# A change to a kernel

A Trainium2 kernel in Tile for eight cores. Each change is traced through the code before it is run; then its result is given, and at the end why.

## The inputs

From the reference program:

~~~python
D_MODEL = 2048
BATCH = 1
SEQ = 256
DEPTH = 2
N_MIXERS = 2
N_HEADS = 16
HEAD_DIM = D_MODEL // N_HEADS
ATTN_WIDTH = N_HEADS * HEAD_DIM
MOBA_BLOCK = 256
MOBA_TOPK = 3
Q_CHUNK = 8
ROPE_THETA = 10000.0
CONV_WIDTH = D_MODEL
CONV_K = 31
RMS_EPS = 1e-6
LN_EPS = 1e-5
NEG = -1e30
N_ATTN_LAYERS = (DEPTH + 1) // 2
N_CONV_LAYERS = DEPTH // 2
kernel_name = "hybrid_moba_conformer_sandwich"
_drawn_inputs = setup_float32
def setup_float32(seed: int = 0) -> dict:
    key = jax.random.key(0)
    ks = jax.random.split(key, 16)
    f32 = jnp.float32
    nrm = lambda k, shape, scale: jax.random.normal(k, shape, f32) * scale
    return {
        "x": nrm(ks[0], (BATCH, SEQ, D_MODEL), 1.0),
        "pre_norm_g": 1.0 + nrm(ks[1], (DEPTH, D_MODEL), 0.05),
        "post_norm_g": 1.0 + nrm(ks[2], (DEPTH, D_MODEL), 0.05),
        "attn_w_in": nrm(ks[3], (N_ATTN_LAYERS, D_MODEL, 4 * ATTN_WIDTH), D_MODEL ** -0.5),
        "attn_w_out": nrm(ks[4], (N_ATTN_LAYERS, ATTN_WIDTH, D_MODEL), ATTN_WIDTH ** -0.5),
        "conv_w_in": nrm(ks[5], (N_CONV_LAYERS, D_MODEL, 3 * CONV_WIDTH), D_MODEL ** -0.5),
        "conv_b_in": nrm(ks[6], (N_CONV_LAYERS, 2 * CONV_WIDTH), 0.02),
        "conv_w_dw": nrm(ks[7], (N_CONV_LAYERS, CONV_K, CONV_WIDTH), CONV_K ** -0.5),
        "conv_b_dw": nrm(ks[8], (N_CONV_LAYERS, CONV_WIDTH), 0.02),
        "conv_ln_g": 1.0 + nrm(ks[9], (N_CONV_LAYERS, CONV_WIDTH), 0.05),
        "conv_ln_b": nrm(ks[10], (N_CONV_LAYERS, CONV_WIDTH), 0.02),
        "conv_w_out": nrm(ks[11], (N_CONV_LAYERS, CONV_WIDTH, D_MODEL), CONV_WIDTH ** -0.5),
        "conv_b_out": nrm(ks[12], (N_CONV_LAYERS, D_MODEL), 0.02),
    }
def setup_float32(seed=0):
    import zlib
    import numpy as np
    out = dict(_drawn_inputs(seed))
    spreads = {}
    factors = {'conv_b_in': 4.332, 'conv_ln_b': 4.847}
    for name, (base, spread) in spreads.items():
        noise = np.random.default_rng([zlib.crc32(name.encode()), seed]).standard_normal(out[name].shape)
        drawn = base * np.exp(spread * noise) if base else spread * noise
        out[name] = __import__('jax').numpy.asarray(drawn.astype(out[name].dtype))
    for name, factor in factors.items():
        out[name] = (out[name] * factor).astype(out[name].dtype)
    return out
def setup_inputs():
    return {k: jnp.asarray(v).astype(jnp.bfloat16) for k, v in setup_float32(0).items()}
~~~

## The kernel

This version passes the check below. Lines that stand in the diff are not repeated here, as marked.

~~~python
import math
import ml_dtypes
import numpy as np
import concourse.bass as bass
from concourse import mybir
BF = mybir.dt.bfloat16
F32 = mybir.dt.float32
ACTF = mybir.ActivationFunctionType
ALU = mybir.AluOpType
AX = mybir.AxisListType
# ... lines 11 to 17 stand in the diff
def _tables():
    p = np.arange(128)
    ident = np.eye(128)
    mask = np.where(p[None, :] > p[:, None], -1e30, 0.0)
    perm = np.zeros((128, 128))
    perm[(p + 64) % 128, p] = 1.0
    m32 = 0.5 * (p[:, None] % 32 == np.arange(32)[None, :])
    e0 = np.zeros((128, 32))
    e0[0, :] = 1.0
    inv = 1.0 / (10000.0 ** (np.arange(64) * 2.0 / 128.0))
    ang = np.arange(256)[None, :] * inv[:, None]
    cos = np.concatenate([np.cos(ang), np.cos(ang)], 0)
    sin = np.concatenate([-np.sin(ang), np.sin(ang)], 0)
    b = np.concatenate([ident, mask, perm, m32, e0, cos, sin], 1).astype(ml_dtypes.bfloat16)
    g128 = (p[:, None] % 32 == p[None, :] % 32).astype(np.float32)
    f = np.concatenate([ident, g128, np.ones((128, 128))], 1).astype(np.float32)
    return b, f
def kernel(tc, ins, outs):
    nc = tc.nc
    G = [list(range(8))]
    tb, tf = _tables()
    tabb = nc.inline_tensor(tb, name="tabb")
    tabf = nc.inline_tensor(tf, name="tabf")
    out = outs[0]
    x = ins["x"]
    w0 = ins["attn_w_in"][0].rearrange("(k p) n -> p k n", p=128)
    wo0 = ins["attn_w_out"][0].rearrange("(k p) n -> p k n", p=128)
    w1 = ins["conv_w_in"][0].rearrange("(k p) n -> p k n", p=128)
    wo1 = ins["conv_w_out"][0].rearrange("(k p) n -> p k n", p=128)
# ... lines 47 to 77 stand in the diff
        m32 = cb[:, 384:416]
        e0 = cb[:, 416:448]
        cosT = cb[:, 448:704]
# ... lines 81 to 131 stand in the diff
        nc.vector.memset(eps6[:], 1e-6)
        eps5 = T([128, 1], "eps5", F32)
        nc.vector.memset(eps5[:], 1e-5)
        U = [T([128, 4, 284], f"U{m}") for m in range(2)]
        for m in range(2):
# ... lines 137 to 157 stand in the diff
            for c in range(4):
                tp = P([128, 4, 256], f"t{c % 2}", "tp", BF)
                for k in range(4):
                    for t in range(2):
# ... lines 162 to 176 stand in the diff
                tmp = T(shape, nm, F32)
                nc.scalar.activation(tmp[:], src, ACTF.Ln, bias=eps[0:shape[0], :], scale=1.0 / n)
                nc.scalar.activation(dst, tmp[:], ACTF.Exp, scale=-0.5)
            r0 = T([128, 2], "r0", F32)
            rsqrt(r0[:], ss[:], 2048, eps6, [128, 2], "lnr0")
            r0w = T([128, 2, 128], "r0w", F32)
            nc.vector.tensor_copy(r0w[:], r0[:].unsqueeze(2).broadcast_to([128, 2, 128]))
            r0p = P([128, 256], "m0", "r0p")
            for t in range(2):
                nc.tensor.matmul(r0p[:, t * 128:(t + 1) * 128], r0w[:, t, :], identf, start=True, stop=True)
            r0b = T([128, 256], "r0b", F32)
            nc.vector.tensor_copy(r0b[:], r0p[:])
            pq = [P([128, 2, 256], "a0", "pq"), P([128, 2, 256], "a1", "pk")]
            for k in range(16):
                for i in range(2):
                    for h in range(2):
# ... lines 193 to 210 stand in the diff
                raw = T([128, 2, 256], f"qraw{i}")
                nc.vector.tensor_tensor(raw[:], pq[i][:], bc2(r0b[:]), ALU.mult)
                sw = P([128, 2, 256], f"m{i}", "sw")
                nc.tensor.matmul(
                    sw[:].rearrange("p a b -> p (a b)"), perm, raw[:].rearrange("p a b -> p (a b)"),
                    start=True, stop=True)
                ra = T([128, 2, 256], f"ra{i}")
                nc.vector.tensor_tensor(ra[:], raw[:], bc2(cosT), ALU.mult)
                rb = T([128, 2, 256], f"rb{i}")
                nc.vector.tensor_tensor(rb[:], sw[:], bc2(sinT), ALU.mult)
                rr = T([128, 2, 256], f"rr{i}")
                nc.vector.tensor_tensor(rr[:], ra[:], rb[:], ALU.add)
                qk.append(rr)
            qr, kr = qk
            Pt = []
            for qt in range(2):
                n = 128 * (qt + 1)
                S = P([128, 2, n], f"t{qt}", f"S{qt}")
                for h in range(2):
                    nc.tensor.matmul(
                        S[:, h, :], qr[:, h, qt * 128:(qt + 1) * 128], kr[:, h, 0:n],
                        start=(h == 0), stop=False, skip_group_check=True)
                    nc.tensor.matmul(
                        S[:, h, qt * 128:(qt + 1) * 128], ident, maskU,
                        start=False, stop=True, skip_group_check=True)
                mx = T([128, 2], f"mx{qt}", F32)
                nc.vector.tensor_reduce(mx[:], S[:], AX.X, ALU.max)
                nm = T([128, 2], f"nm{qt}", F32)
                nc.vector.tensor_scalar(nm[:], mx[:], -scale, None, ALU.mult)
                pe_ = T([128, 2, n], f"pe{qt}")
                sm = T([128, 2], f"sm{qt}", F32)
                for h in range(2):
                    nc.scalar.activation(
                        pe_[:, h, :], S[:, h, :], ACTF.Exp, bias=nm[:, h:h + 1], scale=scale,
                        accum_out=sm[:, h:h + 1])
                rs = T([128, 2], f"rs{qt}", F32)
                nc.vector.reciprocal(rs[:], sm[:])
                pn = T([128, 2, n], f"pn{qt}")
# ... lines 249 to 385 stand in the diff
                    for j in range(4):
                        nc.tensor.matmul(
                            pcv[32 * j:32 * j + 32, :], Wc[:, (c * 4 + j) * 8 + q, :],
# ... lines 389 to 461 stand in the diff
                out=out[0, :, 512 * j:512 * j + 512].rearrange("(r t) c -> t r c", r=8),
                in_=fin[32 * j:32 * j + 32, :, :])
~~~

## The check

Each version is built for the chip and then run in the instruction-level simulator with its race detector on. The run must end, and the outputs must be finite and agree with the reference within bounds. A version can fail by a data race, a semaphore race, a deadlock, NaN or inf, wrong values, a read of memory that it has not written, or a refusal by the build. The simulator fills memory that was never written with NaN and refuses most reads of bytes that still belong to an earlier tile. Tile gives a tile its slot at its first write; tiles of one tag take their slots in the order in which the code first writes them, while other ready work may be reordered; a deadlock over slots is found when the kernel is built.

## Change 1, to the kernel above

~~~diff
--- before.py
+++ after.py
@@ -11,7 +11,7 @@
 ALLC = ("core_a", "core_b", "hbm")
 def input_shard_spec():
     return {
-        "attn_w_out": (None, None, ALLC),
+        "attn_w_out": (None, ALLC, None),
         "conv_w_dw": (None, None, ALLC),
         "conv_b_dw": (None, ALLC),
     }
@@ -47,31 +47,30 @@
     scale = 128.0 ** -0.5
     pid = nc.sync.partition_id()
     pida = nc.scalar.partition_id()
-    pidv = nc.vector.partition_id()
+    pidp = nc.gpsimd.partition_id()
     with tc.sbuf_pool(name="sb", bufs=1) as sb, tc.psum_pool(name="ps", bufs=1) as pp:
         def T(shape, name, dt=BF, tag=None):
             return sb.tile(shape, dt, name=name, tag=tag or name)
         def P(shape, tag, name, dt=F32):
             return pp.tile(shape, dt, name=name, tag=tag)
-        xin = T([128, 2, 2048], "xin", tag="xin")
+        xin = T([128, 2, 2048], "xin")
+        xo = T([32, 2048], "xo")
         cb = T([128, 960], "cb")
         cf = T([128, 384], "cf", F32)
-        vs = T([72, 128], "vs")
+        vs = T([84, 128], "vs")
         W0 = T([128, 16, 4, 256], "W0")
-        WO0 = T([128, 16, 256], "WO0")
+        WO0 = T([128, 2, 2048], "WO0")
         W1 = T([128, 16, 3, 256], "W1")
         WO1b = T([128, 8, 2048], "WO1b")
         gfin = T([128, 512], "gfin")
-        Adw = T([64, 128], "Adw")
-        oz0 = T([128, 8, 256], "oz0")
-        oz1 = T([128, 8, 256], "oz1")
-        yr = T([128, 2, 8, 256], "yr")
-        yr0 = yr[:, 0, :, :]
-        yr1 = yr[:, 1, :, :]
-        fin = yr[:].rearrange("p a b c -> p (a b c)").rearrange("p (r f) -> p r f", r=8)
-        st8 = T([8, 256], "st8", F32)
-        s2all = T([1, 8, 32], "s2all", F32)
-        RX = T([128, 8, 4, 32], "RX")
+        Aq = T([8, 4, 256], "Aq")
+        RYf = T([128, 4, 8, 128], "RYf")
+        RY = [RYf[:, i, :, :] for i in range(4)]
+        fin = RYf[:].rearrange("p a b c -> p (a b c)").rearrange("p (r f) -> p r f", r=8)
+        XA = [T([128, 8, 256], f"XA{i}") for i in range(2)]
+        r2all = T([128, 8, 32], "r2all", F32)
+        RU = T([128, 8, 64], "RU")
+        RZ = T([128, 8, 64], "RZ")
         ident = cb[:, 0:128]
         maskU = cb[:, 128:256]
         perm = cb[:, 256:384]
@@ -81,51 +80,51 @@
         sinT = cb[:, 704:960]
         identf = cf[:, 0:128]
         g128 = cf[:, 128:256]
-        onesf = cf[:, 256:384]
         xv = x[0].rearrange("(t p) c -> p t c", p=128)
-        for c in range(4):
+        kp = lambda ap: ap.rearrange("(k p) -> k p", p=128)
+        def ldx(c):
             nc.sync.dma_start(out=xin[:, :, c * 512:(c + 1) * 512], in_=xv[:, :, c * 512:(c + 1) * 512])
+        def ldw0(i, c, n):
+            nc.sync.dma_start(
+                out=W0[:, n * c:n * c + n, i, :], in_=w0[:, n * c:n * c + n, bass.ds(pid * 256 + 2048 * i, 256)])
         nc.scalar.dma_start(out=cb[:], in_=tabb[:, :])
-        kp = lambda ap: ap.rearrange("(k p) -> k p", p=128)
-        nc.scalar.dma_start(out=vs[0:32, :], in_=ins["pre_norm_g"][:, :].rearrange("l (k p) -> (l k) p", p=128))
-        for c in range(4):
-            nc.sync.dma_start(
-                out=W0[:, 4 * c:4 * c + 4, 0, :], in_=w0[:, 4 * c:4 * c + 4, bass.ds(pid * 256, 256)])
-            nc.sync.dma_start(
-                out=W0[:, 4 * c:4 * c + 4, 1, :], in_=w0[:, 4 * c:4 * c + 4, bass.ds(pid * 256 + 2048, 256)])
+        nc.gpsimd.dma_start(out=vs[0:32, :], in_=ins["pre_norm_g"][:, :].rearrange("l (k p) -> (l k) p", p=128))
+        ldx(0)
+        ldx(1)
+        ldw0(0, 0, 4)
+        ldw0(1, 0, 4)
+        ldx(2)
+        ldx(3)
+        for c in range(1, 4):
+            ldw0(0, c, 4)
+            ldw0(1, c, 4)
+        nc.gpsimd.dma_start(out=vs[32:48, :], in_=kp(ins["conv_ln_g"][0]))
+        nc.gpsimd.dma_start(out=vs[48:64, :], in_=kp(ins["conv_ln_b"][0]))
+        nc.gpsimd.dma_start(out=vs[64:80, :], in_=kp(ins["post_norm_g"][0]))
+        nc.gpsimd.dma_start(out=vs[80:82, :], in_=kp(ins["conv_b_dw"][0]))
+        vs2 = T([4, 128], "vs2")
+        for i in range(2):
+            nc.gpsimd.dma_start(
+                out=vs2[2 * i:2 * i + 2, :], in_=kp(ins["conv_b_in"][0])[bass.ds(pidp * 2 + 16 * i, 2), :])
         nc.scalar.dma_start(out=cf[:], in_=tabf[:, :])
-        nc.scalar.dma_start(out=vs[32:48, :], in_=kp(ins["conv_ln_g"][0]))
-        nc.scalar.dma_start(out=vs[48:64, :], in_=kp(ins["conv_ln_b"][0]))
-        nc.scalar.dma_start(out=vs[64:66, :], in_=kp(ins["post_norm_g"][0])[bass.ds(pida * 2, 2), :])
-        nc.scalar.dma_start(out=vs[66:68, :], in_=kp(ins["conv_b_in"][0])[bass.ds(pida * 2, 2), :])
-        nc.scalar.dma_start(out=vs[68:70, :], in_=kp(ins["conv_b_in"][0])[bass.ds(pida * 2 + 16, 2), :])
-        nc.scalar.dma_start(out=vs[70:72, :], in_=kp(ins["conv_b_dw"][0]))
-        for i in (2, 3):
+        nc.scalar.dma_start(out=xo[:], in_=x[0, bass.ds(pida * 32, 32), :])
+        nc.gpsimd.memset(Aq[:], 0.0)
+        wd = ins["conv_w_dw"][0]
+        nc.gpsimd.dma_start(out=Aq[0:7, :, :], in_=wd[0:28, :].rearrange("(q s) c -> q s c", s=4))
+        nc.gpsimd.dma_start(out=Aq[7:8, 0:3, :], in_=wd[28:31, :].unsqueeze(0))
+        for i in (3, 2):
             for c in range(2):
-                nc.sync.dma_start(
-                    out=W0[:, 8 * c:8 * c + 8, i, :],
-                    in_=w0[:, 8 * c:8 * c + 8, bass.ds(pid * 256 + 2048 * i, 256)])
+                ldw0(i, c, 8)
         nc.sync.dma_start(out=WO0[:], in_=wo0)
         for c in range(4):
             for i in range(3):
                 nc.sync.dma_start(
                     out=W1[:, 4 * c:4 * c + 4, i, :],
                     in_=w1[:, 4 * c:4 * c + 4, bass.ds(pid * 256 + 2048 * i, 256)])
-        nc.gpsimd.memset(Adw[:], 0.0)
-        wd = ins["conv_w_dw"][0]
-        for j in range(8):
-            nc.gpsimd.dma_start(
-                out=Adw[8 * j:8 * j + 7, :].rearrange("q (s c) -> q s c", s=4),
-                in_=wd[0:28, 32 * j:32 * j + 32].rearrange("(q s) c -> q s c", s=4))
-            nc.gpsimd.dma_start(
-                out=Adw[8 * j + 7:8 * j + 8, 0:96].rearrange("q (s c) -> q s c", s=3),
-                in_=wd[28:31, 32 * j:32 * j + 32].unsqueeze(0))
         for j in range(4):
             nc.gpsimd.dma_start(
                 out=gfin[32 * j:32 * j + 32, :],
                 in_=ins["post_norm_g"][1:2, 512 * j:512 * j + 512].broadcast_to([32, 512]))
-        for c in range(4):
-            nc.sync.dma_start(out=WO1b[:, 2 * c:2 * c + 2, :], in_=wo1[:, 8 + 2 * c:10 + 2 * c, :])
         onesb = T([128, 128], "onesb")
         nc.vector.memset(onesb[:], 1.0)
         eps6 = T([128, 1], "eps6", F32)
@@ -137,21 +136,23 @@
             nc.gpsimd.memset(U[m][:], 0.0)
         with tc.collective(
             replica_groups=G,
-            shared_outs=[oz0[:], oz1[:], yr[:], st8[:], s2all[:], RX[:].rearrange("p r a b -> p r (a b)")],
-            sems=8,
+            shared_outs=[t[:] for t in [RYf] + XA + [r2all, RU, RZ]],
+            sems=10,
         ) as cc:
-            def ag(k, dst, src, pat="R p f -> S p R f", acq=None):
-                inc = cc.remote_dma_broadcast_einops(dst, src, remote_sem=cc.sems[k], repeat=pat)
-                cc.wait_inc(cc.sems[k], inc, acquire=[acq if acq is not None else dst])
-            vps = P([128, 72], "m1", "vps", BF)
-            nc.tensor.transpose(vps[:], vs[:], ident[0:72, 0:72])
-            vT = T([128, 72], "vT", F32)
-            nc.vector.tensor_copy(vT[:], vps[:])
-            g0 = lambda k: vT[:, k:k + 1]
-            g1 = lambda k: vT[:, 16 + k:17 + k]
-            bgh = T([128, 2], "bgh", F32)
-            nc.vector.tensor_scalar(bgh[:], vT[:, 68:70], 0.5, None, ALU.mult)
-            xT = T([128, 16, 256], "xT")
+            nsem = iter(range(10))
+            def ag(dst, src, pat="R p f -> S p R f"):
+                sem = cc.sems[next(nsem)]
+                inc = cc.remote_dma_broadcast_einops(dst, src, remote_sem=sem, repeat=pat)
+                cc.wait_inc(sem, inc, acquire=[dst])
+            def a2a(dst, src):
+                sem = cc.sems[next(nsem)]
+                inc = cc.remote_dma_broadcast_einops(dst, src, remote_sem=sem, rearrange="R p S f -> S p R f")
+                cc.wait_inc(sem, inc, acquire=[dst])
+            g0p = P([128, 32], "m1", "g0p", BF)
+            nc.tensor.transpose(g0p[:], vs[0:32, :], ident[0:32, 0:32])
+            gT = T([128, 32], "gT", F32)
+            nc.vector.tensor_copy(gT[:], g0p[:])
+            g1 = lambda k: gT[:, 16 + k:17 + k]
             xg = T([128, 16, 256], "xg")
             ss8 = T([128, 8], "ss8", F32)
             junk = T([128, 512], "junk")
@@ -162,15 +163,22 @@
                         nc.tensor.transpose(
                             tp[:, k, t * 128:(t + 1) * 128],
                             xin[:, t, (4 * c + k) * 128:(4 * c + k + 1) * 128], ident)
-                nc.scalar.copy(xT[:, 4 * c:4 * c + 4, :], tp[:])
-                for k in range(4):
-                    nc.vector.tensor_scalar(
-                        xg[:, 4 * c + k, :], xT[:, 4 * c + k, :], g0(4 * c + k), None, ALU.mult)
+                nc.vector.tensor_tensor(
+                    xg[:, 4 * c:4 * c + 3, :], tp[:, 0:3, :],
+                    gT[:, 4 * c:4 * c + 3].unsqueeze(2).broadcast_to([128, 3, 256]), ALU.mult)
+                nc.scalar.activation(
+                    xg[:, 4 * c + 3, :], tp[:, 3, :], ACTF.Copy, scale=gT[:, 4 * c + 3:4 * c + 4])
             for c in range(4):
                 for t in range(2):
-                    nc.vector.scalar_tensor_tensor(
-                        junk[:], xin[:, t, c * 512:(c + 1) * 512], 1.0, xin[:, t, c * 512:(c + 1) * 512],
-                        ALU.mult, ALU.mult, accum_out=ss8[:, t * 4 + c:t * 4 + c + 1])
+                    if c < 2:
+                        nc.vector.scalar_tensor_tensor(
+                            junk[:], xin[:, t, c * 512:(c + 1) * 512], 1.0, xin[:, t, c * 512:(c + 1) * 512],
+                            ALU.mult, ALU.mult, accum_out=ss8[:, t * 4 + c:t * 4 + c + 1])
+                    else:
+                        junk2 = T([128, 512], "junk2")
+                        nc.scalar.activation(
+                            junk2[:], xin[:, t, c * 512:(c + 1) * 512], ACTF.Square,
+                            accum_out=ss8[:, t * 4 + c:t * 4 + c + 1])
             ss = T([128, 2], "ss", F32)
             nc.vector.tensor_reduce(ss[:], ss8[:].rearrange("p (t c) -> p t c", t=2), AX.X, ALU.add)
             def rsqrt(dst, src, n, eps, shape, nm):
@@ -193,18 +201,6 @@
                         nc.tensor.matmul(
                             pq[i][:, h, :], W0[:, k, i, h * 128:(h + 1) * 128], xg[:, k, :],
                             start=(k == 0 and h == 0), stop=(k == 15), skip_group_check=True)
-            pv = P([128, 2, 256], "a2", "pv")
-            for k in range(16):
-                for t in range(2):
-                    nc.tensor.matmul(
-                        pv[:, t, :], xg[:, k, t * 128:(t + 1) * 128], W0[:, k, 2, :],
-                        start=(k == 0 and t == 0), stop=(k == 15), skip_group_check=True)
-            pz = P([128, 2, 256], "a3", "pz")
-            for k in range(16):
-                for h in range(2):
-                    nc.tensor.matmul(
-                        pz[:, h, :], W0[:, k, 3, h * 128:(h + 1) * 128], xg[:, k, :],
-                        start=(k == 0 and h == 0), stop=(k == 15), skip_group_check=True)
             bc2 = lambda ap: ap.unsqueeze(1).broadcast_to([128, 2, 256])
             qk = []
             for i in range(2):
@@ -249,137 +245,186 @@
                 for h in range(2):
                     nc.vector.tensor_scalar(pn[:, h, :], pe_[:, h, :], rs[:, h:h + 1], None, ALU.mult)
                 Pt.append(pn)
-            vv = T([128, 2, 256], "vv")
-            for t in range(2):
-                nc.scalar.activation(vv[:, t, :], pv[:, t, :], ACTF.Copy, scale=r0[:, t:t + 1])
+            pts = []
+            for h in range(2):
+                ptp = P([128, 3, 128], f"m{h}", "ptp", BF)
+                nc.tensor.transpose(ptp[:, 0, :], Pt[0][:, h, :], ident)
+                nc.tensor.transpose(ptp[:, 1, :], Pt[1][:, h, 0:128], ident)
+                nc.tensor.transpose(ptp[:, 2, :], Pt[1][:, h, 128:256], ident)
+                pt_ = T([128, 3, 128], f"pts{h}")
+                nc.vector.tensor_copy(pt_[:], ptp[:])
+                pts.append(pt_)
+            pz = P([128, 2, 256], "a3", "pz")
+            for k in range(16):
+                for h in range(2):
+                    nc.tensor.matmul(
+                        pz[:, h, :], W0[:, k, 3, h * 128:(h + 1) * 128], xg[:, k, :],
+                        start=(k == 0 and h == 0), stop=(k == 15), skip_group_check=True)
             zr = T([128, 2, 256], "zr")
             nc.vector.scalar_tensor_tensor(zr[:], pz[:], 0.5, bc2(r0b[:]), ALU.mult, ALU.mult)
             zt = T([128, 2, 256], "zt")
             nc.scalar.activation(zt[:], zr[:], ACTF.Tanh)
             sz0 = T([128, 2, 256], "sz0")
             nc.vector.scalar_tensor_tensor(sz0[:], zt[:], 1.0, zr[:], ALU.add, ALU.mult)
-            ozr = [oz0, oz1]
+            pv = P([128, 2, 256], "a2", "pv")
+            for k in range(16):
+                for t in range(2):
+                    nc.tensor.matmul(
+                        pv[:, t, :], xg[:, k, t * 128:(t + 1) * 128], W0[:, k, 2, :],
+                        start=(k == 0 and t == 0), stop=(k == 15), skip_group_check=True)
+            vv = T([128, 2, 256], "vv")
+            for t in range(2):
+                nc.scalar.activation(vv[:, t, :], pv[:, t, :], ACTF.Copy, scale=r0[:, t:t + 1])
+            oz = []
             for h in range(2):
-                ptp = P([128, 3, 128], f"m{h}", "ptp", BF)
-                nc.tensor.transpose(ptp[:, 0, :], Pt[0][:, h, :], ident)
-                nc.tensor.transpose(ptp[:, 1, :], Pt[1][:, h, 0:128], ident)
-                nc.tensor.transpose(ptp[:, 2, :], Pt[1][:, h, 128:256], ident)
-                pts = T([128, 3, 128], f"pts{h}")
-                nc.vector.tensor_copy(pts[:], ptp[:])
                 O = P([128, 256], f"a{h}", "O")
                 hs = slice(h * 128, (h + 1) * 128)
-                nc.tensor.matmul(O[:, 0:256], vv[:, 0, hs], pts[:, 0:2, :].rearrange("p a b -> p (a b)"),
+                nc.tensor.matmul(O[:, 0:256], vv[:, 0, hs], pts[h][:, 0:2, :].rearrange("p a b -> p (a b)"),
                                  start=True, stop=False, skip_group_check=True)
-                nc.tensor.matmul(O[:, 128:256], vv[:, 1, hs], pts[:, 2, :],
+                nc.tensor.matmul(O[:, 128:256], vv[:, 1, hs], pts[h][:, 2, :],
                                  start=False, stop=True, skip_group_check=True)
                 ozh = T([128, 256], f"ozh{h}")
                 nc.vector.tensor_tensor(ozh[:], O[:], sz0[:, h, :], ALU.mult)
-                ag(h, ozr[h][:], ozh[:])
+                oz.append(ozh)
             WO1a = T([128, 8, 2048], "WO1a", tag="W0")
-            for c in range(4):
-                nc.sync.dma_start(out=WO1a[:, 2 * c:2 * c + 2, :], in_=wo1[:, 2 * c:2 * c + 2, :])
-            for k in range(16):
-                wk = W1[:, k, :, :].rearrange("p a b -> p (a b)")
-                if k % 8 < 5:
-                    nc.vector.tensor_scalar(wk, wk, g1(k), None, ALU.mult)
-                else:
-                    nc.scalar.activation(wk, wk, ACTF.Copy, scale=g1(k))
-            py = [P([128, 256], f"t{m}", "py") for m in range(2)]
-            for h in range(2):
-                for m in range(2):
-                    for R in range(8):
-                        nc.tensor.matmul(
-                            py[m][:], WO0[:, 2 * R + h, m * 128:(m + 1) * 128], ozr[h][:, R, :],
-                            start=(h == 0 and R == 0), stop=(h == 1 and R == 7))
-            ysq = T([128, 2, 256], "ysq")
-            ygp = T([128, 2, 256], "ygp")
-            pst = P([1, 256], "m0", "pst")
-            yrr = [yr0, yr1]
-            for m in range(2):
-                nc.scalar.activation(ysq[:, m, :], py[m][:], ACTF.Square)
-                nc.vector.tensor_scalar(ygp[:, m, :], py[m][:], vT[:, 64 + m:65 + m], None, ALU.mult)
-                nc.tensor.matmul(pst[:], onesb[:, 0:1], ysq[:, m, :], start=(m == 0), stop=(m == 1))
-                if m == 0:
-                    ag(2, yr0, ygp[:, 0, :])
-            strow = T([1, 256], "strow", F32)
-            nc.vector.tensor_copy(strow[:], pst[:])
-            ag(4, st8[:], strow[:], pat="R p f -> S (R p) f")
-            ag(3, yr1, ygp[:, 1, :])
-            r1p = P([128, 256], "m1", "r1p")
-            nc.tensor.matmul(r1p[:], onesf[0:8, :], st8[:], start=True, stop=True)
-            r1b = T([128, 256], "r1b")
-            rsqrt(r1b[:], r1p[:], 2048, eps6, [128, 256], "lnr1")
-            hn = T([128, 8, 2, 256], "hn", tag="xg")
-            xTv = xT[:].rearrange("p (r m) t -> p r m t", m=2)
-            tmpy = T([128, 8, 2, 256], "tmpy", tag="xin")
-            bo = T([128, 2048], "bo", tag="WO0")
-            nc.gpsimd.memset(bo[:], 0.0)
-            nc.gpsimd.dma_start(out=bo[0:1, :], in_=ins["conv_b_out"][:, :])
-            for m in range(2):
-                for rr_ in range(0, 8, 2):
-                    nc.vector.tensor_tensor(
-                        tmpy[:, rr_:rr_ + 2, m, :], yrr[m][:, rr_:rr_ + 2, :], bc2(r1b[:]), ALU.mult)
-                    nc.vector.tensor_tensor(
-                        hn[:, rr_:rr_ + 2, m, :], tmpy[:, rr_:rr_ + 2, m, :], xTv[:, rr_:rr_ + 2, m, :], ALU.add)
-            korder = [(R, m) for m in range(2) for R in range(8)]
-            pag = [P([128, 2, 256], "a0", "pag0"), P([128, 2, 256], "a1", "pag1")]
-            for c in range(2):
-                for n_, (R, m) in enumerate(korder):
-                    for i in range(2):
-                        nc.tensor.matmul(
-                            pag[c][:, i, :], W1[:, 2 * R + m, i, c * 128:(c + 1) * 128], hn[:, R, m, :],
-                            start=(n_ == 0 and i == 0), stop=(n_ == 15), skip_group_check=True)
-            pz1 = P([128, 2, 256], "a2", "pz1")
-            for n_, (R, m) in enumerate(korder):
-                for c in range(2):
-                    nc.tensor.matmul(
-                        pz1[:, c, :], W1[:, 2 * R + m, 2, c * 128:(c + 1) * 128], hn[:, R, m, :],
-                        start=(n_ == 0 and c == 0), stop=(n_ == 15), skip_group_check=True)
-            hown = T([128, 16, 32], "hown")
-            nc.vector.tensor_copy(
-                hown[:], hn[:].rearrange("p r m t -> p (r m) t")[:, :, bass.ds(pidv * 32, 32)])
-            X1 = P([128, 512], "a3", "X1")
-            for j in range(4):
-                for c in range(4):
-                    nc.tensor.matmul(
-                        X1[32 * j:32 * j + 32, c * 128:(c + 1) * 128], hown[:, 4 * j + c, :], ident,
-                        start=(c == 0), stop=(c == 3), skip_group_check=True)
-            x1s = T([128, 512], "x1s", F32)
-            nc.vector.tensor_copy(x1s[:], X1[:])
-            xacc = T([128, 1], "xacc", F32)
-            nc.scalar.activation(junk[:], x1s[:], ACTF.Square, accum_out=xacc[:])
-            s2p = P([1, 32], "m0", "s2p")
-            nc.tensor.matmul(s2p[:], xacc[:], g128[:, 0:32], start=True, stop=True)
-            s2r = T([1, 32], "s2r", F32)
-            nc.vector.tensor_copy(s2r[:], s2p[:])
-            ag(5, s2all[:], s2r[:])
-            r2p = P([128, 256], "m1", "r2p")
-            nc.tensor.matmul(r2p[:], onesf[0:1, :], s2all[:].rearrange("p a b -> p (a b)"), start=True, stop=True)
-            r2b = T([128, 256], "r2b", F32)
-            rsqrt(r2b[:], r2p[:], 2048, eps6, [128, 256], "lnr2")
-            wqp = P([128, 64], "m0", "wqp", BF)
-            nc.tensor.transpose(wqp[:], Adw[:], ident[0:64, 0:64])
+            wo1k = lambda k: WO1b[:, k - 8, :] if k >= 8 else WO1a[:, k, :]
+            def ldwo1(ks, evt):
+                for k in ks:
+                    nc.gpsimd.tensor_copy(wo1k(k)[0:1, 0:1], evt)
+                    nc.sync.dma_start(out=wo1k(k), in_=wo1[:, k, :])
+            bank = 0
+            for ch in range(4):
+                snd = T([128, 8, 4, 32], f"snd{ch % 2}")
+                for half in range(2):
+                    py = P([128, 2, 256], f"a{(2 + bank) % 4}", "py")
+                    bank += 1
+                    for c2 in range(2):
+                        ct = ch * 4 + half * 2 + c2
+                        for h in range(2):
+                            nc.tensor.matmul(
+                                py[:, c2, :], WO0[:, h, ct * 128:(ct + 1) * 128], oz[h][:],
+                                start=(c2 == 0 and h == 0), stop=(h == 1), skip_group_check=True)
+                    dst = snd[:, :, 2 * half:2 * half + 2, :]
+                    src = py[:].rearrange("p c (s t) -> p s c t", s=8)
+                    if half == 0:
+                        nc.scalar.copy(dst, src)
+                    else:
+                        nc.vector.tensor_copy(dst, src)
+                a2a(RY[ch], snd[:].rearrange("p s c t -> p s (c t)"))
+            vps = P([128, 82], "m0", "vps", BF)
+            nc.tensor.transpose(vps[:], vs[0:82, :], ident[0:82, 0:82])
+            vT = T([128, 82], "vT", F32)
+            nc.vector.tensor_copy(vT[:], vps[:])
+            vps2 = P([128, 4], "m1", "vps2", BF)
+            nc.tensor.transpose(vps2[:], vs2[:], ident[0:4, 0:4])
+            vT2 = T([128, 4], "vT2", F32)
+            nc.vector.tensor_copy(vT2[:], vps2[:])
+            bgh = T([128, 2], "bgh", F32)
+            nc.vector.tensor_scalar(bgh[:], vT2[:, 2:4], 0.5, None, ALU.mult)
+            xop = P([128, 16, 32], "m0", "xop", BF)
+            for k in range(16):
+                nc.tensor.transpose(xop[:, k, :], xo[:, k * 128:(k + 1) * 128], ident[0:32, 0:32])
+            xoT = T([128, 16, 32], "xoT")
+            nc.vector.tensor_copy(xoT[:], xop[:])
+            gx = [T([128, 16, 32], f"gx{i}") for i in range(2)]
+            for i in range(2):
+                nc.gpsimd.tensor_copy(
+                    gx[i][:], vT[:, 32 + 16 * i:48 + 16 * i].unsqueeze(2).broadcast_to([128, 16, 32]))
+            wqp = P([128, 64], "m1", "wqp", BF)
+            Aq2 = T([8, 8, 4, 32], "Aq2")
+            nc.gpsimd.tensor_copy(Aq2[:], Aq[:].rearrange("q s (j c) -> q j s c", j=8))
+            for j in range(8):
+                nc.tensor.transpose(wqp[:, 8 * j:8 * j + 8], Aq2[:, j, :, :].rearrange("q s c -> q (s c)"), ident[0:8, 0:8])
             wq = T([128, 64], "wq")
             nc.vector.tensor_copy(wq[:], wqp[:])
             Wc = T([128, 64, 32], "Wc")
             nc.gpsimd.tensor_tensor(
                 Wc[:], m32.unsqueeze(1).broadcast_to([128, 64, 32]),
                 wq[:].unsqueeze(2).broadcast_to([128, 64, 32]), ALU.mult)
-            send = T([128, 8, 4, 32], "send")
-            pc = []
+            yT = P([128, 16, 32], "t0", "yT")
+            ysq = T([128, 16, 32], "ysq")
+            ygp = T([128, 16, 32], "ygp")
+            pst = P([128, 32], "m1", "pst")
+            for ch in range(4):
+                cs = slice(4 * ch, 4 * ch + 4)
+                for R in range(8):
+                    nc.tensor.matmul(
+                        yT[:, cs, :], ident, RY[ch][:, R, :],
+                        start=(ch == 0 and R == 0), stop=(R == 7), skip_group_check=True)
+                nc.scalar.activation(ysq[:, cs, :], yT[:, cs, :], ACTF.Square)
+                nc.vector.tensor_tensor(
+                    ygp[:, cs, :], yT[:, cs, :],
+                    vT[:, 64 + 4 * ch:68 + 4 * ch].unsqueeze(2).broadcast_to([128, 4, 32]), ALU.mult)
+                for c in range(4):
+                    nc.tensor.matmul(
+                        pst[:], onesb[:], ysq[:, 4 * ch + c, :],
+                        start=(ch == 0 and c == 0), stop=(ch == 3 and c == 3))
+            ldwo1((8, 9), RY[3][0:1, 0, 0:1])
+            r1 = T([128, 32], "r1")
+            rsqrt(r1[:], pst[:], 2048, eps6, [128, 32], "lnr1")
+            x1 = T([128, 16, 32], "x1")
+            yr_ = T([128, 16, 32], "yr_")
+            for h in range(2):
+                hs = slice(8 * h, 8 * h + 8)
+                nc.vector.tensor_tensor(
+                    yr_[:, hs, :], ygp[:, hs, :], r1[:].unsqueeze(1).broadcast_to([128, 8, 32]), ALU.mult)
+                nc.vector.tensor_tensor(x1[:, hs, :], yr_[:, hs, :], xoT[:, hs, :], ALU.add)
+                ag(XA[h][:], x1[:, hs, :].rearrange("p c t -> p (c t)"))
+            x1q = T([128, 16, 32], "x1q")
+            nc.scalar.activation(x1q[:], x1[:], ACTF.Square)
+            s2p = P([128, 32], "m0", "s2p")
+            for k in range(16):
+                nc.tensor.matmul(s2p[:], onesb[:], x1q[:, k, :], start=(k == 0), stop=(k == 15))
+            r2o = T([128, 32], "r2o", F32)
+            rsqrt(r2o[:], s2p[:], 2048, eps6, [128, 32], "lnr2")
+            ag(r2all[:], r2o[:])
+            r2b = r2all[:].rearrange("p r t -> p (r t)")
+            ldwo1(range(10, 16), XA[1][0:1, 0, 0:1])
+            ldwo1(range(0, 4), XA[1][0:1, 0, 0:1])
+            for k in range(16):
+                wk = W1[:, k, :, :].rearrange("p a b -> p (a b)")
+                nc.vector.tensor_scalar(wk, wk, g1(k), None, ALU.mult)
+            hv = lambda k: XA[k // 8][:, :, 32 * (k % 8):32 * (k % 8) + 32]
+            pag = [P([128, 2, 256], "a0", "pag0"), P([128, 2, 256], "a1", "pag1")]
+            pz1 = P([128, 2, 256], "a2", "pz1")
+            def mm_ag(c, ks):
+                for k in ks:
+                    for i in range(2):
+                        nc.tensor.matmul(
+                            pag[c][:, i, :], W1[:, k, i, c * 128:(c + 1) * 128], hv(k),
+                            start=(k == 0 and i == 0), stop=(k == 15), skip_group_check=True)
+            mm_ag(0, range(0, 8))
+            mm_ag(1, range(0, 8))
+            mm_ag(0, range(8, 16))
+            mm_ag(1, range(8, 16))
+            for k in range(16):
+                for c in range(2):
+                    nc.tensor.matmul(
+                        pz1[:, c, :], W1[:, k, 2, c * 128:(c + 1) * 128], hv(k),
+                        start=(k == 0 and c == 0), stop=(k == 15), skip_group_check=True)
+            X1 = P([128, 512], "a3", "X1")
+            for j in range(4):
+                for c in range(4):
+                    nc.tensor.matmul(
+                        X1[32 * j:32 * j + 32, c * 128:(c + 1) * 128], x1[:, 4 * j + c, :], ident,
+                        start=(c == 0), stop=(c == 3), skip_group_check=True)
+            x1s = T([128, 512], "x1s")
+            nc.scalar.copy(x1s[:], X1[:])
+            sendu = T([128, 8, 2, 32], "sendu")
+            sendz = T([128, 8, 2, 32], "sendz")
             for c in range(2):
                 tt = T([128, 2, 256], f"tt{c}")
-                nc.vector.tensor_tensor(tt[:], pag[c][:], bc2(r2b[:]), ALU.mult)
+                nc.vector.tensor_tensor(tt[:], pag[c][:], bc2(r2b), ALU.mult)
                 th = T([128, 256], f"th{c}")
                 nc.scalar.activation(th[:], tt[:, 1, :], ACTF.Tanh, bias=bgh[:, c:c + 1], scale=0.5)
                 av = T([128, 256], f"av{c}")
-                nc.vector.tensor_scalar(av[:], tt[:, 0, :], vT[:, 66 + c:67 + c], None, ALU.add)
+                nc.vector.tensor_scalar(av[:], tt[:, 0, :], vT2[:, c:c + 1], None, ALU.add)
                 u2 = T([128, 256], f"u2{c}")
                 nc.vector.scalar_tensor_tensor(u2[:], th[:], 1.0, av[:], ALU.add, ALU.mult)
                 for s in range(4):
                     L = min(256, 254 + s)
                     for j in range(4):
-                        eng = nc.vector.tensor_copy if (s + j) % 2 else nc.gpsimd.tensor_copy
+                        eng = nc.scalar.copy if (s + j) % 4 == 0 else nc.vector.tensor_copy
                         eng(U[c][32 * s:32 * s + 32, j, 30 - s:30 - s + L], u2[32 * j:32 * j + 32, 0:L])
                 pcv = P([128, 256], f"t{c}", "pcv")
                 for q in range(8):
@@ -389,73 +434,80 @@
                             U[c][:, j, 4 * q:4 * q + 256],
                             start=(q == 0), stop=(q == 7), skip_group_check=True)
                 nc.vector.tensor_scalar(
-                    send[:, :, c, :], pcv[:].rearrange("p (s t) -> p s t", s=8), vT[:, 70 + c:71 + c], None, ALU.add)
-            zr1 = T([128, 2, 256], "zr1")
-            nc.vector.scalar_tensor_tensor(zr1[:], pz1[:], 0.25, bc2(r2b[:]), ALU.mult, ALU.mult)
-            zt1 = T([128, 2, 256], "zt1")
+                    sendu[:, :, c, :], pcv[:].rearrange("p (s t) -> p s t", s=8), vT[:, 80 + c:81 + c], None, ALU.add)
+            a2a(RU[:], sendu[:].rearrange("p s c t -> p s (c t)"))
+            zr1 = T([128, 2, 256], "zr1", tag="zr")
+            nc.vector.scalar_tensor_tensor(zr1[:], pz1[:], 0.25, bc2(r2b), ALU.mult, ALU.mult)
+            zt1 = T([128, 2, 256], "zt1", tag="zt")
             nc.scalar.activation(zt1[:], zr1[:], ACTF.Tanh, scale=2.0)
             for c in range(2):
                 nc.vector.scalar_tensor_tensor(
-                    send[:, :, 2 + c, :], zt1[:, c, :].rearrange("p (s t) -> p s t", s=8), 1.0,
+                    sendz[:, :, c, :], zt1[:, c, :].rearrange("p (s t) -> p s t", s=8), 1.0,
                     zr1[:, c, :].rearrange("p (s t) -> p s t", s=8), ALU.add, ALU.mult)
-            rx3 = RX[:].rearrange("p r a b -> p r (a b)")
-            inc = cc.remote_dma_broadcast_einops(
-                rx3, send[:].rearrange("p r a b -> p r (a b)"), remote_sem=cc.sems[6],
-                rearrange="R p S f -> S p R f")
-            cc.wait_inc(cc.sems[6], inc, acquire=[rx3])
-            usq = T([128, 8, 2, 2, 32], "usq")
-            nc.vector.tensor_copy(usq[:, :, :, 0, :], RX[:, :, 0:2, :])
-            nc.vector.tensor_tensor(usq[:, :, :, 1, :], RX[:, :, 0:2, :], RX[:, :, 0:2, :], ALU.mult)
-            pls = P([128, 64], "m0", "pls")
-            for k in range(16):
-                nc.tensor.matmul(
-                    pls[:], onesb[:], usq[:, k // 2, k % 2, :, :].rearrange("p a b -> p (a b)"),
-                    start=(k == 0), stop=(k == 15))
-            mu = T([128, 32], "mu", F32)
-            nc.vector.tensor_scalar(mu[:], pls[:, 0:32], 1.0 / 2048, None, ALU.mult)
+            a2a(RZ[:], sendz[:].rearrange("p s c t -> p s (c t)"))
+            ldwo1(range(4, 8), RZ[0:1, 0, 0:1])
+            ru = RU[:].rearrange("p r (c t) -> p (r c) t", c=2)
+            rz = RZ[:].rearrange("p r (c t) -> p (r c) t", c=2)
+            pls = P([128, 2, 32], "m0", "pls")
+            usq = T([128, 16, 32], "usq", tag="rr1")
+            nc.vector.tensor_tensor(usq[:], ru, ru, ALU.mult)
+            for k in range(16):
+                nc.tensor.matmul(pls[:, 0, :], onesb[:], ru[:, k, :],
+                                 start=(k == 0), stop=(k == 15), skip_group_check=True)
+            mu = T([128, 32], "mu")
+            nc.vector.tensor_scalar(mu[:], pls[:, 0, :], 1.0 / 2048, None, ALU.mult)
+            muf = T([128, 32], "muf", F32)
+            nc.vector.tensor_scalar(muf[:], pls[:, 0, :], 1.0 / 2048, None, ALU.mult)
             m2 = T([128, 32], "m2", F32)
-            nc.vector.tensor_tensor(m2[:], mu[:], mu[:], ALU.mult)
+            nc.vector.tensor_tensor(m2[:], muf[:], muf[:], ALU.mult)
+            for k in range(16):
+                nc.tensor.matmul(pls[:, 1, :], onesb[:], usq[:, k, :],
+                                 start=False, stop=(k == 15), skip_group_check=True)
             var = T([128, 32], "var", F32)
-            nc.vector.scalar_tensor_tensor(var[:], pls[:, 32:64], 1.0 / 2048, m2[:], ALU.mult, ALU.subtract)
+            nc.vector.scalar_tensor_tensor(var[:], pls[:, 1, :], 1.0 / 2048, m2[:], ALU.mult, ALU.subtract)
             nc.vector.tensor_scalar(var[:], var[:], 0.0, None, ALU.max)
-            rstd = T([128, 32], "rstd", F32)
+            rstd = T([128, 32], "rstd")
             rsqrt(rstd[:], var[:], 1, eps5, [128, 32], "lnv")
-            shp = [128, 8, 2, 32]
-            bcm = lambda ap: ap.unsqueeze(1).unsqueeze(1).broadcast_to(shp)
-            gk = lambda o: vT[:, o:o + 16].rearrange("p (r m) -> p r m", m=2).unsqueeze(3).broadcast_to(shp)
-            u1 = T(shp, "lu1", F32)
-            nc.vector.tensor_tensor(u1[:], RX[:, :, 0:2, :], bcm(mu[:]), ALU.subtract)
-            nc.vector.tensor_tensor(u1[:], u1[:], bcm(rstd[:]), ALU.mult)
-            nc.vector.tensor_tensor(u1[:], u1[:], gk(32), ALU.mult)
-            v1 = T(shp, "lv1")
-            nc.vector.tensor_tensor(v1[:], u1[:], gk(48), ALU.add)
-            tl = T(shp, "ltl")
-            nc.scalar.activation(tl[:], v1[:], ACTF.Tanh, scale=0.5)
-            w2 = T(shp, "lw2")
-            nc.vector.scalar_tensor_tensor(w2[:], tl[:], 1.0, v1[:], ALU.add, ALU.mult)
-            uz = T(shp, "uz")
-            nc.vector.tensor_tensor(uz[:], w2[:], RX[:, :, 2:4, :], ALU.mult)
+            bo = T([1, 2048], "bo", tag="xo")
+            nc.gpsimd.dma_start(out=bo[:], in_=ins["conv_b_out"][:, :])
             Y = P([128, 512], "a0", "Y")
             for j in range(4):
-                nc.tensor.matmul(Y[32 * j:32 * j + 32, :], e0, bo[:, 512 * j:512 * j + 512],
+                nc.tensor.matmul(Y[32 * j:32 * j + 32, :], onesb[0:1, 0:32], bo[:, 512 * j:512 * j + 512],
                                  start=True, stop=False, skip_group_check=True)
-            for n_, k in enumerate(list(range(8, 16)) + list(range(8))):
-                wo = WO1b[:, k - 8, :] if k >= 8 else WO1a[:, k, :]
-                for j in range(4):
-                    nc.tensor.matmul(
-                        Y[32 * j:32 * j + 32, :], uz[:, k // 2, k % 2, :], wo[:, 512 * j:512 * j + 512],
-                        start=False, stop=(n_ == 15), skip_group_check=True)
+            d0 = T([128, 16, 32], "d0", tag="qraw0")
+            dg = T([128, 16, 32], "dg", tag="qraw1")
+            dr = T([128, 16, 32], "dr", tag="ra0")
+            v1 = T([128, 16, 32], "lv1", tag="ra1")
+            tl = T([128, 16, 32], "ltl", tag="rb0")
+            vz = T([128, 16, 32], "lvz", tag="rb1")
+            uz = T([128, 16, 32], "uz", tag="rr0")
+            bcm = lambda ap: ap.unsqueeze(1).broadcast_to([128, 8, 32])
+            halves = [slice(8, 16), slice(0, 8)]
+            for hs in halves:
+                nc.vector.tensor_tensor(d0[:, hs, :], ru[:, hs, :], bcm(mu[:]), ALU.subtract)
+                nc.vector.tensor_tensor(dg[:, hs, :], d0[:, hs, :], gx[0][:, hs, :], ALU.mult)
+            for n_, hs in enumerate(halves):
+                nc.vector.tensor_tensor(dr[:, hs, :], dg[:, hs, :], bcm(rstd[:]), ALU.mult)
+                nc.vector.tensor_tensor(v1[:, hs, :], dr[:, hs, :], gx[1][:, hs, :], ALU.add)
+                nc.scalar.activation(tl[:, hs, :], v1[:, hs, :], ACTF.Tanh, scale=0.5)
+                nc.vector.tensor_tensor(vz[:, hs, :], v1[:, hs, :], rz[:, hs, :], ALU.mult)
+                nc.vector.scalar_tensor_tensor(uz[:, hs, :], tl[:, hs, :], 1.0, vz[:, hs, :], ALU.add, ALU.mult)
+                for k in range(hs.start, hs.stop):
+                    for j in range(4):
+                        nc.tensor.matmul(
+                            Y[32 * j:32 * j + 32, :], uz[:, k, :], wo1k(k)[:, 512 * j:512 * j + 512],
+                            start=False, stop=(k == 7), skip_group_check=True)
             yacc = T([128, 1], "yacc", F32)
             nc.scalar.activation(junk[:], Y[:], ACTF.Square, accum_out=yacc[:])
             fp = P([128, 1], "m1", "fp")
             nc.tensor.matmul(fp[:], g128, yacc[:], start=True, stop=True)
+            yg = T([128, 512], "yg", F32, tag="xin")
+            nc.vector.tensor_tensor(yg[:], Y[:], gfin[:], ALU.mult)
             rf = T([128, 1], "rf", F32)
             rsqrt(rf[:], fp[:], 2048, eps6, [128, 1], "lnf")
-            yn = T([128, 512], "yn", F32)
-            nc.vector.scalar_tensor_tensor(yn[:], Y[:], rf[:], gfin[:], ALU.mult, ALU.mult)
-            of = T([128, 512], "of")
-            nc.vector.tensor_tensor(of[:], yn[:], x1s[:], ALU.add)
-            ag(7, fin, of[:])
+            of = T([128, 512], "of", tag="sz0")
+            nc.vector.scalar_tensor_tensor(of[:], yg[:], rf[:], x1s[:], ALU.mult, ALU.add)
+            ag(fin, of[:])
         for j in range(4):
             eng = (nc.sync, nc.scalar)[j % 2]
             eng.dma_start(
~~~

### Trace

1. The diff by hunk.
- `attn_w_out` is sharded on dim 1.
- Loads: `xo`, `vs2`, `Aq` are new. `WO0` is [128,2,2048]. Received tiles become `RYf`, `XA`, `r2all`, `RU`, `RZ`.
- Collective: 10 sems, helpers `ag` and `a2a`.
- Prologue: `xg` straight from PSUM `tp`, squares split over two engines.
- Attention: `pz` and `pv` moved after softmax, `ptp` moved up.
- Projection: partial sums `py`, four exchanges, sum in `yT` (t0), `pst`, `x1`, two gathers.
- Conv layer: `W1` scaling moved, `hv(k)` operand, `sendu`/`sendz`, `pls` split, tags reused, `bo` one row, `of`.

2. Does `WO0` match its source? The shard is 256 rows by 2048, so `(k p) n -> p k n` gives [128,2,2048]. Core features are pid*256+h*128, and `WO0[:, h, ct*128:...]` meets `oz[h]`. Each core produces a partial y for all 16 column tiles, so a sum over cores is owed; step 5 follows it.

3. Are all `vs` bytes that are read written? The rows are 0:32, 32:48, 48:64, 64:80 and 80:82. The readers are `vs[0:32]` and `vs[0:82]`; rows 82 and 83 are never read. `conv_b_dw` is 256 long per core, which gives 2 rows. `vs2` takes rows pid*2 and pid*2+16, so `vT2[:, 0:2]` is the value bias and `vT2[:, 2:4]` the gate bias. Their uses in `av` and `bgh` agree.

4. `xg`: `tp` is 4*256*2 = 2048 bytes, one bank. VectorE reads `tp[:, 0:3, :]` and ScalarE reads `tp[:, 3, :]`. Can they collide? The Trainium skill's PSUM page makes even two reads of one bank and quadrant an error. Both are accesses to one tile, and Tile orders two engines on one bank within a tensor, so the pair is serialized. Column 3 uses g0 index 4c+3, which is right. `ss8` columns t*4+c are all written: c 0,1 on VectorE, 2,3 on ScalarE.

5. Exchange, ch=0: half 0 uses bank a2, half 1 a3; ch=1 a0, a1; ch=3 ends on a1. In each, c2=0,h=0 starts the bank, c2=1 finds clear bits and overwrites, then h=1 adds. The a2 slot waits for `vv` reading `pv`, a3 for `zr`, a0 and a1 for the `ozh` reads. `snd` is [p,s,c,t], flattened to [128,8,128], and `RY[ch]` is [128,8,128]. `yT` is 16*32*4 = 2048 bytes. Only ch=0,R=0 starts; ch=1..3 first writes land on clear bits and R=1..7 add. The middle reads of `yT[:, cs, :]` do not alter the bits. Gains `vT[:, 64+4ch:...]` match ct.

6. Semaphores: four `RY`, two `XA`, `r2all`, `RU`, `RZ`, `fin` make 10 calls of `next(nsem)` against `range(10)` and `sems=10`. Each semaphore has one transfer and one wait, so no two transfers share a count.

7. `fin` views all of `RYf`: 4*8*128 = 4096 = 8*512. May a peer write it while this core still reads `RY`? The matmuls reading `RY` feed `x1`, `XA`, and this core's `sendu`, which every peer needs before its `of`. One reader is outside that chain: the GpSimd copy in `ldwo1((8, 9), RY[3][0:1, 0, 0:1])`. It feeds the loads of `WO1b` 8 and 9, which feed this core's `Y` but no earlier send. That read is covered by Tile's collective ready signals, which peers wait for before writing a destination; the local reads of `RYf` precede the signal for `fin`. The older kernel's `fin` also aliased received data, and here the handshake is what answers it.

8. `ldwo1` writes one element by GpSimd, then DMA overwrites the row; Tile orders that WAW pair. Are all 16 loaded? 8,9; 10..15; 0..3; 4..7: yes. `WO1a` takes slot W0 at its first write, after `pv`, the last `W0` reader. 8*2048*2 = 32768 bytes equals `W0`. The events wait on `RY[3]`, `XA[1]` and `RZ`, whose sends do not need those weights, so no cycle arises.

9. Conv weights: `Aq` is memset, then rows 0:7 and row 7 taps 0..2 are loaded. `Aq2[q,j,s,c]` transposed for j=0, 3, 7 fills `wqp` columns 0..7, 24..31, 56..63 with partition s*32+c. That agrees with `Wc[:, (c*4+j)*8+q, :]`. Each output has an even count, unit step and a start on a 4-byte boundary, so the 2-byte pair rule holds.

10. `x1`: `pst` holds the sum on all partitions through `onesb` [128,128]. `xoT` is this core's 32 tokens. `XA[h]` is [128,8,256], and `hv(k)` is [128,8,32], token R*32+t, channel tile k; k=0, 9, 15 give `XA[0]` 0, `XA[1]` 32, `XA[1]` 224. `W1[:, k, ...]` is in the same order and its scaling is written before the matmuls. The 3-D moving operand has 256 elements, equal to the output's. `mm_ag` starts once per bank at k=0,i=0.

11. `pls`: 256 bytes in m0. Slice 0 starts the bank; slice 1 uses `start=False` throughout. Does slice 1 add stale data? The k=0 start of slice 0 cleared the whole bank's bits, and nothing wrote slice 1's columns since, so its k=0 overwrites. The matmuls sit on one in-order engine. `mu` reading slice 0 against slice 1 writes is a same-bank pair, ordered by Tile.

12. Output: `Y` starts per j on its own quadrant with K=1, `onesb[0:1, 0:32]` and `bo` [1,512]. Halves run k=8..15, then 0..7, stopping at 7. The product (tanh+1)*v1*rz keeps the factors 0.5 and 0.25*2. `of` = Y*gfin*rf + x1s, as before. The `of` operands are all in SBUF; `yg` has one PSUM input.

13. Tags: `usq` in rr1, `uz` in rr0, `d0` to `lvz` in the RoPE slots, `of` in sz0, `yg` in xin, `bo` in xo. Each former tile's last read is earlier in code and needs nothing from the new tile. PSUM tags remain a0-a3, t0, t1, m0, m1: 8 banks.

14. Space: the large tiles up to `RZ` total about 137,100 bytes; `U`, `xg`, `junk`, RoPE and softmax bring about 166,000; the rest about 201,000. The limit is near 212,992, so about 12 KB remains.

15. Precision: `mu`, `rstd`, `r1`, `x1s` and the partial y sums become bf16. Each adds roughly 2^-9 relative error, unlikely to exceed bounds for bf16 inputs. Statistics accumulate in fp32.

16. No fault was found. The riskiest new access is the remote `fin` write over `RY[3]` against the GpSimd event read, closed by the collective's ready signal on `RYf`. Next are the `pls` slice without a start, closed by slice 0's `start=(k == 0)`, and the bf16 rounding. The forecast is that the version should pass.

Verdict before the run: it passes the check (chance of passing: 80 in 100).

### Result

The version failed with a data race.

~~~text
concourse.bass_interp.WorkerRaceCondition: Worker process crashed during simulation: 1 (exit code 1), 2 (exit code 1), 3 (exit code 1), 4 (exit code 1), 5 (exit code 1), 6 (exit code 1), 8 (exit code 1)
Worker 1 raised bass_rust.RaceCondition: Multi-core race on RYf_117: prior op issued by core 0, current op issued by core 6 (detected on core 0)
WRITE(RYf_117) without proper synchronization with prior op READ(RYf_117) which is core 0 Pool instruction #28, but this WRITE is only synchronized with core 0 Pool instructions through #26.
Prior Instruction I-649 :  PL TensorCopy out=[dt.bfloat16@WO1b_114_set+2048:[[16384, 1], [1, 1]]] in=[dt.bfloat16@RYf_117_set+3072:[[4096, 1], [1, 1]]]  update:S[Pool_88]++1 layer=timed_kernel
Current Instruction I-1132 :  PL RemoteDMABroadcastHostgenTriggerAnt wait:S[DVE_88]>=127 out=[dt.bfloat16@RYf_117_set:[[4096, 128], [1, 4096]]] in=[dt.bfloat16@of_1130_set:[[512, 128], [1, 512]]] contiguous_bytes=1024 remote_sem=110 remote_sem_name=collective_9_88 local_sem_update=SyncUpdate(sync_type='semaphore', id=133, ant_name='DMAHOSTGEN2_88', update_mode='sem-add-imm', update_value=16, update_reg=None) src_stride_d=0 src_stride_i=262144 src_stride_j=0 dst_stride_s=1024 dst_stride_i=262144 dst_stride_j=0 dim_i=128 dim_j=1 dst_shared=False cce=0 cce_dtype=0 replica_group_size=8 port_peer_o [cut]
Prior Instruction Traceback:
File "kernel.py", line 362, in kernel
ldwo1((8, 9), RY[3][0:1, 0, 0:1])
File "kernel.py", line 293, in ldwo1
nc.gpsimd.tensor_copy(wo1k(k)[0:1, 0:1], evt)
Current Instruction Traceback:
File "kernel.py", line 510, in kernel
ag(fin, of[:])
File "kernel.py", line 145, in ag
inc = cc.remote_dma_broadcast_ein
~~~

## Trying a fix

The message sets core 6's write to `RYf`, `ag(fin, of[:])`, against core 0's Pool read #28, known to that write only through #26. Source offset 3072 is 3*8*128, the start of `RY[3]`; output offset 2048 is `WO1b` row 1, so k=9. The read is the second copy of `ldwo1((8, 9), RY[3][0:1, 0, 0:1])`; #27 is likely its k=8 twin. The change added this read. It feeds only weight loads and the local `Y`, hence no send that precedes a peer's `fin`. Step 7 named it, but wrongly trusted a ready signal to cover it. One repair is an event outside `RYf`. ScalarE's `ysq[:, 12]` is computed from `RY[3]`, is local and is never rewritten. The other `ldwo1` events read `XA[1]` and `RZ`, each received only once, so they stay.

~~~diff
--- before.py
+++ after.py
@@ -360,5 +360,5 @@
                         pst[:], onesb[:], ysq[:, 4 * ch + c, :],
                         start=(ch == 0 and c == 0), stop=(ch == 3 and c == 3))
-            ldwo1((8, 9), RY[3][0:1, 0, 0:1])
+            ldwo1((8, 9), ysq[0:1, 12, 0:1])
             r1 = T([128, 32], "r1")
             rsqrt(r1[:], pst[:], 2048, eps6, [128, 32], "lnr1")
~~~

Only the TensorE reads of `RYf` remain, and they reach every peer through `yT`, `x1` and the exchanges before `fin`. The new event is a one-element bf16 read of a finished local tile; it adds no space, semaphore or slot wait, and `r1` needs `ysq` anyway, so no cycle appears. The race stopped the run at the last exchange, so a value error from the bf16 statistics could still show. Chance of passing: 85 in 100.

The patched version passed the check.

The pass confirms that the Pool read of `RYf` was the fault and that the check finds no second one behind it. The patched version was not run on a chip. The patch cures the fault by removing that read. The loads of rows 8 and 9 now wait also for the last `RY[3]` sums in `yT` and for ScalarE's square. `ygp[0:1, 12, 0:1]` would be another local event.

## Why change 1 failed

The rule, from the message, is that a remote write must be synchronized with every earlier local read of its destination. A later Pool send does not by its place in the queue prove that an earlier Pool copy has completed. Before the change no weight load took its event from a received buffer, and the printed readers of `yr` were `tmpy` operations that led through `hn` and `hown` to the `s2all` send.

On a chip only the checker objects: the copied element is overwritten by `nc.sync.dma_start(out=wo1k(k), ...)`, so its value does not matter.

The trace in hindsight. Step 7 went wrong. It found the exact pair and noted that the copy feeds "no earlier send", then closed it with "That read is covered by Tile's collective ready signals, which peers wait for before writing a destination; the local reads of `RYf` precede the signal for `fin`." No printed line gives such a signal for the second use of `RYf`: `shared_outs` names it once, and `ag` has only the push and `cc.wait_inc`. The wait declares a count for this core's later accesses; it does not tell a peer that the buffer is free.

The step also credited the handshake with protecting `fin` here; in the older kernel data flow did it. Following the copy's consumers to a send that peers need would have shown none before `of`. Step 16 repeated the false closure. Step 15 lists `r1` among the values that become bf16, but its forerunner `r1b` was already a bf16 tile; this had no part in the failure. The semaphore count of step 6 and the bank order of steps 5 and 11 hold on recount.

To carry over. When a received buffer is reused as the destination of a later remote push, trace every local reader, a dummy one-element event read included, to a send or signal that each peer waits for before that push. Program order on the Pool queue and `cc.wait_inc` do not supply that link.
